# A change to a kernel

A Trainium2 kernel in raw Bass. Each change is traced through the code before it is run; then its result is given, and at the end why.

## The inputs

From the reference program:

~~~python
D_MODEL = 1024
BATCH = 1
SEQ = 512
DEPTH = 1
CHUNK = 64
ROPE_THETA = 10000.0
RMS_EPS = 1e-6
NEG_INF = -1e30
A_HEADS = 8
A_HEAD_DIM = 64
A_WIDTH = A_HEADS * A_HEAD_DIM
IDX_HEADS = 8
IDX_DIM = 64
IDX_ROPE_DIM = 32
TOPK_MAX = 256
SPARSE_Q_BLOCK = 32
B_HEADS = 8
B_NOPE_DIM = 64
B_ROPE_DIM = 32
B_QK_DIM = B_NOPE_DIM + B_ROPE_DIM
B_V_DIM = 64
B_WIDTH = B_HEADS * B_V_DIM
Q_LORA = 384
KV_LORA = 256
DENSE_Q_BLOCK = 128
D_MIX = A_WIDTH + B_WIDTH
IN_SPLITS = (A_WIDTH, A_WIDTH, A_WIDTH, A_WIDTH, IDX_HEADS * IDX_DIM, IDX_DIM, IDX_HEADS,
             Q_LORA, KV_LORA, B_ROPE_DIM, B_WIDTH)
D_IN = 4 * A_WIDTH + IDX_HEADS * IDX_DIM + IDX_DIM + IDX_HEADS + Q_LORA + KV_LORA + B_ROPE_DIM + B_WIDTH
DEPTH_2 = 4
N_MIXERS = 3
BLOCK = 128
N_BUCKETS = 32
MAX_DISTANCE = 128
N_BIAS_CH = 16
DA_HEADS = 8
DA_QK_DIM = 64
DA_V_DIM = 2 * DA_QK_DIM
SB_HEADS = 16
SB_DIM = D_MODEL // SB_HEADS
SW_Q_HEADS = 16
SW_KV_HEADS = 4
SW_DIM = 64
SW_WINDOW = 128
D_FF = 2752
def setup_inputs(seed=0):
    out = dict(first_inputs(seed))
    for name, value in second_inputs(seed + 1).items():
        if name != "x":
            out[name + "_2"] = value
    return out
def setup_inputs(seed=0):
    import zlib
    import numpy as np
    out = dict(_drawn_inputs(seed))
    spreads = {}
    factors = {'norm_gain': 3.956,
     'a_q_norm': 8.0,
     'a_k_norm': 8.0,
     'b_q_latent_norm': 8.0,
     'b_kv_latent_norm': 8.0,
     'b_q_norm': 8.0,
     'b_k_norm': 8.0,
     'sw_sinks_2': 64.0,
     'rel_bias_2': 2.798,
     'attn_norm_2': 8.0,
     'ffn_norm_2': 8.0,
     'da_lambda_2': 8.0,
     'da_subln_2': 8.0,
     'sw_w_qkv_2': 5.435,
     'ffn_conv_b_2': 8.0}
    for name, (base, spread) in spreads.items():
        noise = np.random.default_rng([zlib.crc32(name.encode()), seed]).standard_normal(out[name].shape)
        drawn = base * np.exp(spread * noise) if base else spread * noise
        out[name] = __import__('jax').numpy.asarray(drawn.astype(out[name].dtype))
    for name, factor in factors.items():
        out[name] = (out[name] * factor).astype(out[name].dtype)
    return out
~~~

## The kernel

This version passes the check below. Parts that the changes do not touch are left out, as marked.

~~~python
from contextlib import ExitStack
from itertools import chain as joined
import math
import numpy as np
import concourse.bass as bass
from concourse import mybir
F32 = mybir.dt.float32
F32R = mybir.dt.float32r
ALU = mybir.AluOpType
ACT = mybir.ActivationFunctionType
AX = mybir.AxisListType
P = 128
S = 512
# ... lines 14 to 49 left out
MIXER = ("diff", "stick", "window", "diff")
# ... lines 51 to 71 left out
    def at(self, name, k):
        return self.base.get(name, 0) + k
# ... lines 74 to 101 left out
def some_after(table, unit, first=0):
# ... lines 103 to 106 left out
TILES = KT
QK_V = ("qk", "qk", "v") * 4
PIECES_OF = {"diff": QK_V, "stick": QK_V, "window": ("k", "q", "v", "q", "q", "q")}
SUMS_AHEAD = 2
STARTS = {"diff": (24, 47, 70, 92, 115, 139, 163, 184), "stick": (24, 46, 68, 91, 115, 139, 163, 181),
          "window": (33, 46, 60, 68, 76, 84, 92, 100)}
# ... lines 113 to 119 left out
HI_AT["window"] = {4: (0, 1), 5: (1, 2), 6: (4, 0), 7: (6, 0), 8: (7, 2)}
def plan_stages():
# ... lines 122 to 129 left out
    def mix(mixer):
# ... lines 131 to 138 left out
        elif mixer == "stick":
# ... lines 140 to 171 left out
    stages, at = {}, {}
# ... lines 173 to 177 left out
def piece_ends(stages):
    ends = []
    for name, b in stages.items():
        for j in range(b.totals.get("piece", 0)):
            if name.startswith("mix"):
                ends.append(("pu_ready", b.at("pu_ready", 2 * j + 2)))
            elif name.startswith("down"):
# ... lines 185 to 191 left out
            elif name.startswith("expand"):
                ends.append(("unit_ready", b.at("unit_ready", 8 if name == "expand_kv" else 4 * j + 4)))
            elif name == "heads":
                ends.append(("unit_ready", b.at("unit_ready", 2 * j + 2)) if j % 2 else
                            ("half_used", b.at("half_used", j // 2 + 1)))
            elif name == "index_q":
                ends.append(("unit_ready", b.at("unit_ready", (2, 4, 8)[j])))
            elif name == "gates":
                ends.append(("unit_ready", b.at("unit_ready", GATE_UNITS[("gate", 2 * j + 1)] + 1)))
            elif name == "attn":
# ... lines 202 to 211 left out
class Memory:
    def __init__(self, nc, ctx):
# ... lines 214 to 248 left out
        o = base
        self.q_a = self.at("q_a", [P, TT, 4, P], o)
        self.k_a = self.at("k_a", [P, TT, 4, P], o + 8192)
        self.v_a = self.at("v_a", [P, TT, 4, P], o + 16384)
        self.q_i = self.at("q_i", [P, TT, 4, P], o + 24576)
        self.gate = self.at("gate", [P, KT, S], o + 32768)
        self.k_b = self.at("k_b", [P, B_HEADS, TT, B_QK], o + 49152)
        self.misc = self.at("misc", [P, TT, MISC], o + 61440)
        self.tmp = self.at("tmp", [P, 2048], o + 63104)
        self.misc_f = self.at("misc_f", [P, S], o + 65152)
        self.trig_a = self.at("trig_a", [P, TT, 96], o + 63104)
        self.q_b = self.at("q_b", [P, B_HEADS, TT, B_QK], o + 71296)
        self.rows = self.at("rows", [P, N_ROWS], o + 83584)
        self.turn_a = [self.at(f"turn_a{i}", [P, TT, 2 * A_DIM], o + 84352 + 2048 * i) for i in range(2)]
        self.turn_b = [self.at(f"turn_b{i}", [P, TT, 2 * B_ROPE], o + 45056 + 1024 * i) for i in range(2)]
        self.trig_b = self.at("trig_b", [P, TT, 48], o + 88448)
        self.chunk = self.at("chunk", [P, S], o + 89728)
        self.ss = self.at("ss", [P, 64], o + 91776)
        self.ssv = self.at("ssv", [P, 64], o + 92032)
        self.ssy = self.at("ssy", [P, 64], o + 92288)
        ct_at = [(o + 2048 * k, o + 4096 + 2048 * k, end - 4096 + 2048 * k) for k in range(2)]
        ct_at += [(o + 8192 + 2048 * k, o + 14336 + 2048 * k, o + 71296 + 2048 * k) for k in range(3)]
        self.ct_h = [self.at(f"ct_h{k}", [P, S], at[0], F32R) for k, at in enumerate(ct_at)]
        self.ct_l = [self.at(f"ct_l{k}", [P, S], at[1], F32R) for k, at in enumerate(ct_at)]
        self.csq = [self.at(f"csq{k}", [P, S], at[2]) for k, at in enumerate(ct_at)]
        self.tmp_a = self.at("tmp_a", [P, 2048], o + 32768)
        self.sq_b = [self.at(f"sq_b{i}", [P, 32, B_QK], o + 12288 * i) for i in range(2)]
        self.sq_a = self.at("sq_a", [P, 32, A_DIM], o + 16384)
        self.v_b = self.at("v_b", [P, TT, 512], end - 8192)
        small = self.small
        self.nmax = self.at("nmax", [P, 2, 2, TT], small)
        self.lsum = self.at("lsum", [P, 2, 2, TT], small + 64)
        self.rl = self.at("rl", [P, 2, 2, TT], small + 128)
        self.c1 = self.at("c1", [P, TT], small + 192)
        self.lsink = self.at("lsink", [P, 2, 2, TT], small + 448)
        self.w8 = self.at("w8", [P, 3, 8], small + 224)
        self.wsc = self.at("wsc", [P, TT, 8], small + 320)
        self.latent_scale = self.at("latent_scale", [P, 2, TT], small + 448)
        self.q_norm = self.at("q_norm", [P, 2, 32], small + 512)
        self.kr = self.at("kr", [P, TT, B_ROPE], small + 768)
        xh_at = self.place["xh"]
        self.qp = [self.at(f"qp{i}", [P, S], o + 63104 + 4096 * i) for i in range(2)]
        self.kp = [self.at(f"kp{i}", [P, S], o + 65152 + 4096 * i) for i in range(2)]
        self.kdup = self.at("kdup", [P, TT, P], o + 32768)
        self.kip = self.at("kip", [P, S], o + 34816)
        self.qip = [self.at(f"qip{i}", [P, S], o + 36864 + 2048 * i) for i in range(4)]
        self.ot = [self.at("ot0", [P, S], xh_at + 30720), self.at("ot1", [P, S], self.place["var"])]
        self.acc = [None, self.at("acc1", [P, 256], o + 61440), self.at("acc2", [P, 384], o + 92544),
                    self.at("acc3", [P, 512], self.place["var"])]
        relu_at = [[o + 63104, o + 64128, o + 65664], [o + 67712, o + 20480, o + 22016]]
        self.relu = [[self.at(f"relu{j}{i}", [P, CAUSAL_W[i]], relu_at[j][i - 1]) for i in range(1, TT)]
                     for j in range(2)]
        self.mask = self.at("mask", [P, PACKED], o + 24576)
        assert self.place["xl"] == xh_at + 16384
        self.e_1 = [[self.at(f"e_1{i}{j}", [P, PACKED], xh_at + 10240 * i + 5120 * j) for j in range(2)]
                    for i in range(2)]
        self.at_1 = [self.at(f"at_1{j}", [P, PACKED], xh_at + 20480 + 5120 * j) for j in range(2)]
        self.o1h = [self.at(f"o1h{f}", [P, S], o + 2048 * f, F32R) for f in range(4)] + [
            self.at(f"o1h{4 + f}", [P, S], o + 71296 + 3072 * f, F32R) for f in range(4)]
        self.o1l = [self.at(f"o1l{f}", [P, S], o + 8192 + 2048 * f, F32R) for f in range(4)] + [
            self.at(f"o1l{4 + f}", [P, S], o + 49152 + 3072 * f, F32R) for f in range(4)]
        o = base
        self.oh = self.at("oh", [P, KT, S], o, F32R)
        self.ol = self.at("ol", [P, KT, S], o + 16384, F32R)
        self.qt = [self.at(f"qt{i}", [P, S], o + 32768 + 2048 * i) for i in range(2)]
        self.kt = [self.at(f"kt{i}", [P, S], o + 36864 + 2048 * i) for i in range(2)]
        self.v = [self.at(f"v{i}", [P, TT, 256], o + 40960 + 4096 * i) for i in range(2)]
        self.e = [[self.at(f"e{i}{j}", [P, PACKED], o + 49152 + 10240 * i + 5120 * j) for j in range(2)]
                  for i in range(2)]
        self.aT = [self.at(f"aT{i}", [P, PACKED], o + 69632 + 5120 * i) for i in range(2)]
        self.toep = [self.at(f"toep{i}", [P, 2, S], o + 79872 + 4096 * i) for i in range(2)]
        self.ov = [self.at(f"ov{i}", [P, S], o + 88064 + 2048 * i) for i in range(2)]
        self.od = [self.at(f"od{i}", [P, S], o + 92160 + 2048 * i) for i in range(3)]
        self.z = [self.at(f"z{i}", [P, PACKED], o + 49152 + 5120 * i) for i in range(4)]
        self.sp = [self.at(f"sp{i}", [P, PACKED], o + 69632 + 5120 * i) for i in range(2)]
        self.aT_s = [self.at(f"aT_s{i}", [P, PACKED], o + 79872 + 5120 * i) for i in range(2)]
        self.above = self.at("above", [P, PACKED], o + 90112)
        self.strict = self.at("strict", [P, S], o + 95232)
        self.kd = [self.at(f"kd{g}", [P, 2, S], o + (36864, 40960, 88064, 92160)[g], F32R) for g in range(4)]
        self.qw = [[self.at(f"qw0{j}", [P, S], o + 14336 + 16384 * j, F32R) for j in range(2)],
                   [self.at(f"qw1{j}", [P, S], sq_at + 2048 * j, F32R) for j in range(2)]]
        self.v_w = self.at("v_w", [P, TT, 256], o + 45056)
        self.e_w = [self.at(f"e_w{i}", [P, 896], o + 49152 + 3584 * i) for i in range(4)]
        self.kn = [self.at(f"kn{u}", [P, S], o + 49152 + 3584 * (2 + u)) for u in range(2)]
        self.at_w = [self.at(f"at_w{i}", [P, 896], o + 63488 + 3584 * i) for i in range(2)]
        self.wbias = self.at("wbias", [P, N_CH, 256], o + 70656)
        self.hh = self.at("hh", [P, F_TILES, S], o, F32R)
        self.hl = self.at("hl", [P, F_TILES, S], o + 45056, F32R)
        self.taps = [[self.at(f"taps{i}{j}", [P, S], o + 90112 + 4096 * i + 2048 * j) for j in range(2)]
                     for i in range(2)]
        self.u = [self.at(f"u{j}", [P, S], sq_at + 2048 * j) for j in range(2)]
        assert end <= nc.sbuf_usable_end, (end, nc.sbuf_usable_end)
        def psum(name, width):
            return ctx.enter_context(nc.psum_tensor(name, [P, width], F32))
        self.ring = [psum(f"ring{i}", 512) for i in range(4)]
        self.turn = psum("turn", 1536)
        self.out = psum("out", 512)
        self.ctx = ctx
        self.sem = {}
    def __getitem__(self, name):
        if name not in self.sem:
            self.sem[name] = self.ctx.enter_context(self.nc.semaphore(name))
        return self.sem[name]
    place = {}
    def at(self, name, shape, offset, dt=F32):
        self.place[name] = offset
        return self.nc.alloc_sbuf_tensor_at(name, shape, dt, offset=offset)
    def keep(self, name, shape, dt=F32):
        size = 4 * int(np.prod(shape[1:]))
        t = self.at(name, shape, self.top, dt)
        self.top += -(-size // 32) * 32
        return t
def rearranged(t, pattern, **sizes):
    return t[:].rearrange(pattern, **sizes)
def three_passes(pe, out, w_hi, w_lo, x_hi, x_lo, first, last, weights_stationary=True):
    passes = [(w_hi, x_hi), (w_hi, x_lo), (w_lo, x_hi)]
    if not weights_stationary:
        passes = [(x_hi, w_hi), (x_hi, w_lo), (x_lo, w_hi)]
    for n, (stationary, moving) in enumerate(passes):
        ins = pe.matmul(out, stationary, moving, start=first and n == 0, stop=last and n == 2)
    return ins
def tensor_program(pe, m, st, plan):
    by_vector = vector_pieces(st)
    def wait_piece(b, k):
        p = b.at("piece", k)
        if p in by_vector:
            pe.wait_ge(m["own_lo"], by_vector.index(p) + 1)
        else:
            pe.wait_ge(m["lo_done"], p - sum(v < p for v in by_vector))
    def wait_unit_free(b, k):
        if b.at("unit_taken", k) >= 4:
            pe.wait_ge(m["unit_taken"], b.at("unit_taken", k) - 3)
    def feature_group(slot, half, k, x, out):
        w = slice(k * 256 + half * P, k * 256 + (half + 1) * P)
        return three_passes(pe, out, m.whi[slot][:, w], m.wlo[slot][:, w], *x, k == 0, k == KT - 1)
    def first_piece(b, nb, signal):
        wait_piece(b, 0)
        slot = b.slot("piece", 0, SLOTS)
        out = [m.ring[b.slot("unit_ready", half, 4)][:] for half in range(2)]
        for half in range(2):
            wait_unit_free(b, half)
            for k in range(KT - 1):
                if half == 0:
                    pe.wait_ge(m["xl_ready"], b.at("xl_ready", k + 1 - KT))
                feature_group(slot, half, k, X[k], out[half])
                yield
        pe.wait_ge(m["xl_ready"], b.at("xl_ready", 0))
        for half in range(2):
            feature_group(slot, half, KT - 1, X[KT - 1], out[half]).then_inc(m[signal], 1)
            if half == 0:
                square_sum(nb)
            yield
    def feature_piece(b, j, xs):
        wait_piece(b, j)
        slot = b.slot("piece", j, SLOTS)
        for half in range(2):
            wait_unit_free(b, 2 * j + half)
            out = m.ring[b.slot("unit_ready", 2 * j + half, 4)][:]
            for k in range(KT):
                ins = feature_group(slot, half, k, xs[k], out)
            ins.then_inc(m["unit_ready"], 1)
    def token_group(slot, t, k, out):
        w = slice(k * 256, (k + 1) * 256)
        tok = slice(t * P, (t + 1) * P)
        return three_passes(pe, out[:, (t % 2) * 256:(t % 2 + 1) * 256], m.whi[slot][:, w], m.wlo[slot][:, w],
                            m.xh[:, k, tok], m.xl[:, k, tok], k == 0, k == KT - 1, weights_stationary=False)
    def token_piece(b, j):
# ... lines 416 to 482 left out
    def expand_unit(b, n, j, t, lo, cols, width, tiles, sums=iter(()), first=True, last=True):
# ... lines 484 to 487 left out
        for i, (k, tile) in enumerate(tiles):
            w = slice(k * width + lo, k * width + lo + cols)
            passes = [(m.ct_h[tile], m.whi), (m.ct_h[tile], m.wlo), (m.ct_l[tile], m.whi)]
            for x, weights in passes:
                begins = first and i == 0 and weights is m.whi and x is passes[0][0]
                ends = last and i == len(tiles) - 1 and x is m.ct_l[tile]
                ins = pe.matmul(out, x[:, tok], weights[slot][:, w], start=begins, stop=ends)
# ... lines 495 to 577 left out
        for n, unit in enumerate(GATES):
# ... lines 579 to 585 left out
    def attn(b, ob):
# ... lines 587 to 624 left out
        for s in range(PAIRS + 2):
# ... lines 626 to 635 left out
            elif s == PAIRS:
# ... lines 637 to 790 left out
        for at, to in places:
# ... lines 792 to 885 left out
    def mix_window(b, nb, ob):
        work, starts = Work(project(b, "window", nb), early_out(ob, b, m.ol)), STARTS["window"]
# ... lines 888 to 910 left out
        for t in range(TILES + 2):
# ... lines 912 to 919 left out
            elif t == TILES:
# ... lines 921 to 937 left out
        slot, unit = b.slot("piece", LAST, SLOTS), 2 * LAST
# ... lines 939 to 944 left out
    for name in plan:
# ... lines 946 to 948 left out
        elif name == "gates":
            gates(b)
        elif name == "index_q":
            index_q(b)
        elif name == "heads":
            heads(b)
        elif name.startswith("latents"):
            feature_piece(b, 0, X)
        elif name == "expand_q":
            expand_q(b)
        elif name == "expand_kv":
            expand_kv(b)
        elif name == "attn":
            attn(b, st["w_out"])
        elif name == "w_out":
            residual(b, lambda k: (m.o1h[(k + 4) % KT][:], m.o1l[(k + 4) % KT][:]), (KT,), 2)
        elif name.startswith("mix"):
            run = {"diff": mix_diff, "stick": mix_stick, "window": mix_window}[MIXER[int(name[-1])]]
            run(b, st[f"norm_a{name[-1]}"], st[f"w_o{name[-1]}"])
        elif name.startswith("w_o"):
            residual(b, lambda k: (m.oh[:, k, :], m.ol[:, k, :]), (KT,), 2)
        elif name.startswith("up"):
            up(b, st[f"norm_f{name[-1]}"])
        elif name.startswith("down"):
# ... lines 973 to 976 left out
def pool_program(pool, m, st, n_pieces):
    b = st["attn"]
    by_vector = vector_pieces(st)
    def normalise(p):
        pool.wait_ge(m["rl_ready"], b.at("rl_ready", 2 * p + 2))
        for i in range(TT):
            row = m.e_1[p % 2][1][:, BLOCK_OFF[i]:BLOCK_OFF[i] + CAUSAL_W[i]]
            pool.tensor_scalar(row, row, m.rl[:, p % 2, 1, i:i + 1], None, ALU.mult).then_inc(m["normed_1"], 1)
# ... lines 985 to 1000 left out
    for p in range(1, n_pieces):
        if p == b.at("piece", 3):
            for pair in range(PAIRS):
                normalise(pair)
# ... lines 1005 to 1044 left out
def scalar_program(act, m, d, st, plan, n_pieces, out):
# ... lines 1046 to 1081 left out
        n, at, groups = ROOTS[name]
# ... lines 1083 to 1099 left out
        unit = m.ring[b.slot("unit_ready", u, 4)]
# ... lines 1101 to 1129 left out
        for u, unit in enumerate((2, 3, 6, 7)):
# ... lines 1131 to 1188 left out
    def heads(b):
        def take(u):
            x, t = (m.k_a, m.q_a, m.v_a)[u // 4], u % 4
            act.wait_ge(m["unit_ready"], b.at("unit_ready", u + 1))
            act.activation(x[:, t], m.ring[b.slot("unit_ready", u, 4)][:].rearrange("p (f c) -> p f c", c=P), ACT.Copy,
                           scale=m.rtok[:, t:t + 1]).then_inc(m["unit_taken"], 1)
# ... lines 1195 to 1203 left out
        take(0)
        take(1)
        split_hi(b, 3)
        take(2)
        take(3)
# ... lines 1209 to 1211 left out
        take(4)
        take(5)
        split_hi(b, 5)
        take(6)
        take(7)
# ... lines 1217 to 1219 left out
        take(8)
        take(9)
        split_hi(b, 7)
        take(10)
        take(11)
# ... lines 1225 to 1259 left out
    def hi_at(b, mixer, step, place):
        for j, where in HI_AT[mixer].items():
            if where == (step, place):
                split_hi(b, j)
# ... lines 1264 to 1269 left out
    def mix_diff(b, layer):
# ... lines 1271 to 1275 left out
        for t in range(TILES + 2):
            hi_at(b, "diff", t, 0)
# ... lines 1278 to 1290 left out
                    load_bias(t + 2)
            hi_at(b, "diff", t, 1)
            if 1 <= t < TILES + 1:
                h = t - 1
                act.wait_ge(m["o_taken"], b.at("o_taken", h + 1))
                if h >= 2:
                    act.wait_ge(m["osum_done"], b.at("osum_done", h - 1))
                act.activation(m.sq[:, h % 2, :], m.od[h % 3][:], ACT.Square).then_inc(m["osq_ready"], 1)
            hi_at(b, "diff", t, 2)
            if 1 <= t < TILES + 1:
                h = t - 1
                act.wait_ge(m["ov_ready"], b.at("ov_ready", h + 1))
                act.activation(m.ov[h % 2][:], m.ov[h % 2][:], ACT.Ln).then_inc(m["oln_ready"], 1)
                act.wait_ge(m["oln_ready"], b.at("oln_ready", h + 1))
                act.activation(m.ov[h % 2][:], m.ov[h % 2][:], ACT.Exp, scale=-0.5).then_inc(m["ors_ready"], 1)
    def take_out(b, t):
        act.wait_ge(m["pv_done"], b.at("pv_done", t + 1))
        act.activation(m.oh[:, t, :], m.out[:], ACT.Copy).then_inc(m["oh_ready"], 1)
    def mix_stick(b):
        act.dma_start(m.strict[:], d["strict"]).then_inc(m["strict_landed"], 16)
        split_hi(b, 2)
        def softplus(h):
            t, j = divmod(h, 2)
            sp = m.sp[j][:]
            act.wait_ge(m["su_taken"], b.at("su_taken", 8 * t + 7 + j))
            if h >= 2:
                act.wait_ge(m["arg_ready"], b.at("arg_ready", h - 1))
            act.activation(sp, m.z[h % 4][:], ACT.Abs).then_inc(m["absed"], 1)
            act.wait_ge(m["absed"], b.at("absed", h + 1))
            act.activation(sp, sp, ACT.Exp, scale=-1.0).then_inc(m["expabs"], 1)
            act.wait_ge(m["expabs"], b.at("expabs", h + 1))
            act.activation(sp, sp, ACT.Ln, bias=1.0).then_inc(m["lned"], 1)
        def above_zero(h):
            act.wait_ge(m["su_taken"], b.at("su_taken", 8 * (h // 2) + 7 + h % 2))
            act.wait_ge(m["scanned"], b.at("scanned", TT * h))
            act.activation(m.above[:], m.z[h % 4][:], ACT.Relu).then_inc(m["above_ready"], 1)
        def weights(h):
            act.wait_ge(m["turned"], b.at("turned", h + 1))
            if h >= 2:
                act.wait_ge(m["pv_done"], b.at("pv_done", h // 2))
            act.activation(m.aT_s[h % 2][:], m.turn[:, 0:PACKED], ACT.Exp).then_inc(m["at_ready"], 1)
        for t in range(TILES + 1):
            hi_at(b, "stick", t, 0)
            if t >= 1:
                if t < TILES:
                    above_zero(2 * t - 1)
                weights(2 * t - 2)
            if t < TILES:
                softplus(2 * t)
                above_zero(2 * t)
            if 1 <= t < SUMS_AHEAD:
                weights(2 * t - 1)
            hi_at(b, "stick", t, 1)
            if t < TILES:
                softplus(2 * t + 1)
            if t >= SUMS_AHEAD:
                weights(2 * t - 1)
            if t == TILES - 1:
                above_zero(2 * t + 1)
            if t >= 1:
                take_out(b, t - 1)
            hi_at(b, "stick", t, 2)
    def mix_window(b):
        for q in range(4):
            src = bass.AP(tensor=d["band_store"].tensor, offset=4 * q * P * 384 + P - 1,
                          ap=[[383, P], [P * 384, 4], [1, 256]])
            act.dma_start(m.wbias[:, 4 * q:4 * q + 4, :], src).then_inc(m["wbias_landed"], 16)
        def keys_high(g):
            act.wait_ge(m["pu_taken"], b.at("pu_taken", g // 2 + 1))
            for to in range(2):
                act.activation(m.kd[g][64 * to:64 * to + 64, 0, :], m.kn[g // 2][64 * (g % 2):64 * (g % 2) + 64, :],
                               ACT.Copy).then_inc(m["k_high"], 1)
        def queries_high(t):
            act.wait_ge(m["pu_taken"], b.at("pu_taken", WINDOW_Q_UNIT[t] + 1))
            if t >= 2:
                act.wait_ge(m["su_ready"], b.at("su_ready", 8 * t - 8))
            for j in range(2):
                half = slice(64 * j, 64 * j + 64)
                act.activation(m.qw[t % 2][j][half, :], m.qt[t % 2][half, :], ACT.Copy).then_inc(m["q_high"], 1)
        split_hi(b, 2)
# ... lines 1371 to 1377 stand in the diff
                act.wait_ge(m["pv_done"], b.at("pv_done", t))
            act.activation(m.at_w[0][:], m.turn[:, 0:896], ACT.Copy).then_inc(m["at_ready"], 1)
        for t in range(TILES + 2):
            hi_at(b, "window", t, 0)
            if t < TILES:
                for i in range(TT):
                    tile_exps(b, t, i, lambda j: m.e_w[2 * (t % 2) + j], BAND_W, BAND_OFF)
# ... lines 1385 to 1402 stand in the diff
            act.preload_act_table_set("natural_log_exp_and_others")
        for g in range(4):
            for c in range(parts):
                if not (mixer and g == 0):
                    split_hi(b, g * parts + c + 2)
            for k in (2 * g, 2 * g + 1):
                act.wait_ge(m["unit_taken"], b.at("unit_taken", k + 1))
                if gain is not None:
                    split_x(b, k, gain)
                    square(b, k)
                elif k == KT - 1:
                    last_end(b, st["norm_last"], st["final"])
                else:
                    square(b, k)
                    act.activation(m.h[:, k, :], m.h[:, k, :], ACT.Copy,
                                   scale=m.cols[:, C_FINAL + k:C_FINAL + k + 1]).then_inc(m["gained"], 1)
    def last_end(b, nb, fb):
        k = KT - 1
        for half, tok in enumerate(TOKENS):
            act.wait_ge(m["unit_taken"], b.at("unit_taken", k + 1 + half))
            act.wait_ge(m["sq_added"], b.at("sq_added", k - 2))
            act.activation(m.sq[:, k % 2, tok], m.h[:, k, tok], ACT.Square).then_inc(m["sq_ready"], 1)
            act.activation(m.h[:, k, tok], m.h[:, k, tok], ACT.Copy,
                           scale=m.cols[:, C_FINAL + k:C_FINAL + k + 1]).then_inc(m["gained"], 1)
            act.wait_ge(m["sq_summed"], nb.at("sq_summed", half + 1))
            act.activation(m.y[:, tok], m.out[:, tok], ACT.Ln, bias=m.eps[:], scale=1.0 / D).then_inc(m["lnv_ready"], 1)
            act.wait_ge(m["lnv_ready"], nb.at("lnv_ready", half + 1))
            act.activation(m.y[:, tok], m.y[:, tok], ACT.Exp, scale=-0.5).then_inc(m["rs_ready"], 1)
        act.wait_ge(m["out_ready"], fb.at("out_ready", len(RESULT) + 2))
        act.dma_start(out[:, RESULT[1], TOKENS[1]], m.h[:, RESULT[1], TOKENS[1]]).then_inc(m["out_stored"], 16)
    def up(b):
        act.preload_act_table_set("silu_and_others")
        for t in range(UP_PIECES):
            split_hi(b, t + 2)
            act.wait_ge(m["conv_cols"], b.at("conv_cols", t + 1))
            cols, taps = m.conv[t % 2], m.taps[t % 2]
            rows = HALF if t == LAST else P
            for g in range(1 if t == LAST else 2):
                act.wait_ge(m["unit_taken"], b.at("unit_taken", 2 * t + (2 if t == LAST else g + 1)))
                act.activation(taps[g][:], m.u[g][:], ACT.Identity, scale=cols[:, 4 * g + 2:4 * g + 3],
                               bias=cols[:, 4 * g + 3:4 * g + 4]).then_inc(m["tap2"], 1)
            act.wait_ge(m["tap0"], b.at("tap0", 2 * t + 1))
            act.activation(taps[0][0:rows, :], taps[0][0:rows, :], ACT.Silu).then_inc(m["silu"], 1)
    FIRST = {"index_q": index_q, "latents_q": latents_q, "expand_q": expand_q, "latents_kv": latents_kv,
             "expand_kv": expand_kv, "heads": heads, "gates": gates, "attn": attn}
    for name in plan:
        b = st[name]
        layer = int(name[-1]) if name[-1].isdigit() else None
        if name == "first":
            first(b)
        elif name.startswith("norm") and name != "norm_last":
            norm(b)
        elif name in FIRST:
            FIRST[name](b)
        elif name == "w_out":
            residual(b, 1, C_ATTN)
        elif name.startswith("mix"):
            if MIXER[layer] == "diff":
                mix_diff(b, layer)
            elif MIXER[layer] == "stick":
                mix_stick(b)
            else:
                mix_window(b)
        elif name.startswith("w_o"):
            residual(b, 1, C_FFN + KT * layer, mixer=True)
        elif name.startswith("up"):
            up(b)
        elif name.startswith("down"):
            residual(b, len(DOWN_K), None if layer == N_LAYERS - 1 else C_ATTN + KT * (layer + 1))
def vector_program(dve, m, st, plan):
    class Steps:
        n = 0
        def done(self, ins):
            ins.then_inc(m["dve_step"], 1)
            self.n += 1
        def settle(self):
            dve.wait_ge(m["dve_step"], self.n)
    own = Steps()
    by_vector = vector_pieces(st)
    def chain(ins):
# ... lines 1483 to 1553 left out
        n, at, groups = ROOTS[name]
# ... lines 1555 to 1561 left out
        n, at, groups = ROOTS[name]
# ... lines 1563 to 1578 left out
        for table, at in zip(tables, gains):
# ... lines 1580 to 1627 left out
        at = ROOTS[name][1]
# ... lines 1629 to 1711 left out
        for n, unit in enumerate(GATES):
# ... lines 1713 to 1742 left out
    def attn(b):
# ... lines 1744 to 1757 left out
        def normalise(p):
            dve.wait_ge(m["rl_ready"], b.at("rl_ready", 2 * p + 1))
            for i in range(TT):
                row = m.e_1[p % 2][0][:, BLOCK_OFF[i]:BLOCK_OFF[i] + CAUSAL_W[i]]
                dve.tensor_scalar(row, row, m.rl[:, p % 2, 0, i:i + 1], None, ALU.mult).then_inc(m["normed"], 1)
# ... lines 1763 to 1780 left out
        for s in range(PAIRS + 3):
# ... lines 1782 to 1788 left out
            if s < PAIRS:
                take_reciprocal(s, 0)
                normalise(s)
# ... lines 1792 to 1807 left out
    def take_qk_v(b, unit, factor):
# ... lines 1809 to 1815 left out
        elif n % 2 == 0:
# ... lines 1817 to 1880 left out
        dve.wait_ge(m["oh_ready"], b.at("oh_ready", t + 1))
        dve.tensor_tensor(m.ol[:, t, :], m.out[:], m.oh[:, t, :].bitcast(F32), ALU.subtract).then_inc(m["ol_ready"], 1)
    def mix_stick(b):
        take_qk_v(b, 0, 0.125)
        take_qk_v(b, 1, 0.125)
        dve.wait_ge(m["strict_landed"], 16)
        def sums(h):
            z, sp = m.z[h % 4], m.sp[h % 2]
            dve.wait_ge(m["lned"], b.at("lned", h + 1))
            dve.wait_ge(m["above_ready"], b.at("above_ready", h + 1))
            for i in range(TT):
                at = slice(BLOCK_OFF[i], BLOCK_OFF[i] + CAUSAL_W[i])
                dve.tensor_tensor_scan(sp[:, at][:, ::-1], m.above[:, at][:, ::-1], sp[:, at][:, ::-1], 0.0,
                                       ALU.add, ALU.add).then_inc(m["scanned"], 1)
            dve.wait_ge(m["scanned"], b.at("scanned", TT * h + TT))
            dve.tensor_tensor(z[:], z[:], sp[:], ALU.subtract).then_inc(m["arg_ready"], 1)
        for t in range(TILES + 2):
            if SUMS_AHEAD <= t < TILES + 1:
                sums(2 * t - 2)
            if t < TILES:
                if t >= 2:
                    dve.wait_ge(m["turned"], b.at("turned", 2 * t - 2))
                for i in range(TT):
                    for j in range(2):
                        u, n = 8 * t + 2 * i + j, CAUSAL_W[i]
                        dve.wait_ge(m["su_ready"], b.at("su_ready", u + 1))
                        dve.tensor_tensor(m.z[(2 * t + j) % 4][:, BLOCK_OFF[i]:BLOCK_OFF[i] + n], m.ring[2 + j][:, 0:n],
                                          m.strict[:, S - n:S], ALU.add).then_inc(m["su_taken"], 1)
                if t == TILES - 1:
                    take_qk_v(b, 3 * t + 1, 0.125)
                take_qk_v(b, 3 * t + 2, 0.125)
            if 2 <= t != TILES:
                take_low(b, t - 2)
            if 1 <= t < SUMS_AHEAD:
                sums(2 * t - 2)
            if 1 <= t < TILES + 1:
                sums(2 * t - 1)
            if t == TILES:
                take_low(b, t - 2)
            if t < TILES:
                take_qk_v(b, 3 * t + 3, 0.125)
            if t < TILES - 2:
                take_qk_v(b, 3 * t + 4, 0.125)
    def mix_window(b):
        def take(unit):
            if unit >= 12:
                return
            if unit == 4:
                take_rtok(b)
            if unit in (4, 5):
                take_v(b, unit, m.v_w, unit - 4)
            elif unit >= 2:
                take_feature(b, unit, m.qt[unit % 2], -0.125)
            else:
                take_feature(b, unit, m.kn[unit], 1.0)
        def keys_low(g):
            dve.wait_ge(m["k_high"], b.at("k_high", 2 * g + 2))
            half = slice(64 * (g % 2), 64 * (g % 2) + 64)
            for to in range(2):
                dve.tensor_tensor(m.kd[g][64 * to:64 * to + 64, 1, :], m.kn[g // 2][half, :],
                                  m.kd[g][half, 0, :].bitcast(F32), ALU.subtract).then_inc(m["k_low"], 1)
        def queries_low(t):
            dve.wait_ge(m["q_high"], b.at("q_high", 2 * t + 2))
            for j in range(2):
                half, other = slice(64 * j, 64 * j + 64), slice(64 - 64 * j, 128 - 64 * j)
                dve.tensor_tensor(m.qw[t % 2][j][other, :], m.qt[t % 2][half, :],
                                  m.qw[t % 2][j][half, :].bitcast(F32), ALU.subtract).then_inc(m["q_low"], 1)
        def normalise(t):
            dve.wait_ge(m["exped"], b.at("exped", 8 * t + 8))
            dve.wait_ge(m["sunk"], b.at("sunk", 2 * t + 2))
            dve.tensor_tensor(m.lsum[:, t % 2, :, :], m.lsum[:, t % 2, :, :], m.lsink[:, t % 2, :, :],
                              ALU.add).then_inc(m["lsum"], 1)
            dve.wait_ge(m["lsum"], b.at("lsum", t + 1))
            dve.reciprocal(m.rl[:, t % 2, :, :], m.lsum[:, t % 2, :, :]).then_inc(m["rl_ready"], 1)
            dve.wait_ge(m["rl_ready"], b.at("rl_ready", t + 1))
            for i in range(TT):
                row = m.e_w[2 * (t % 2)][:, BAND_OFF[i]:BAND_OFF[i] + BAND_W[i]]
                dve.tensor_scalar(row, row, m.rl[:, t % 2, 0, i:i + 1], None, ALU.mult).then_inc(m["normed"], 1)
        def weights_1(t):
            dve.wait_ge(m["turned"], b.at("turned", 2 * t + 2))
# ... lines 1961 to 1969 stand in the diff
            if t < TILES:
                if t >= 2:
                    dve.wait_ge(m["turned"], b.at("turned", 2 * t - 2))
                for i in range(TT):
                    for j in range(2):
                        u, (lo, n) = 8 * t + 2 * i + j, BAND[i]
                        dve.wait_ge(m["su_ready"], b.at("su_ready", u + 1))
                        dve.tensor_tensor_reduce(m.e_w[2 * (t % 2) + j][:, BAND_OFF[i]:BAND_OFF[i] + n],
                                                 m.ring[2 + j][:, 0:n], m.wbias[:, 2 * t + j, 256 - n:256], 1.0,
                                                 m.neg_sinks[:, 2 * t + j:2 * t + j + 1], ALU.add, ALU.min,
# ... lines 1980 to 2001 stand in the diff
    def piece_low(p):
        slot = p % SLOTS
        dve.wait_ge(m["hi_done"], p)
        dve.tensor_tensor(m.wlo[slot][:], m.raw[slot][:], m.whi[slot][:].bitcast(F32),
                          ALU.subtract).then_inc(m["own_lo"], 1)
    def last_residual(b, nb):
        chain(dve.memset(m.eps[:], EPS))
        for k in range(KT - 1):
            wait_unit(b, k)
            dve.tensor_tensor(m.h[:, k, :], ring(b, k)[:], m.h[:, k, :], ALU.add).then_inc(m["unit_taken"], 1)
            if k >= 1:
                add_square(b, k - 1)
        k = KT - 1
        add_square(b, k - 1)
        for half, tok in enumerate(TOKENS):
            wait_unit(b, k + half)
            dve.tensor_tensor(m.h[:, k, tok], ring(b, k + half)[:, 0:S // 2], m.h[:, k, tok],
                              ALU.add).then_inc(m["unit_taken"], 1)
            dve.wait_ge(m["sq_ready"], b.at("sq_ready", k + half + 1))
            dve.wait_ge(m["sq_added"], b.at("sq_added", k - 1))
            dve.tensor_tensor(m.var[:, tok], m.var[:, tok], m.sq[:, k % 2, tok], ALU.add).then_inc(m["sq_added"], 1)
            dve.wait_ge(m["lnv_ready"], nb.at("lnv_ready", half + 1))
            dve.tensor_scalar(m.var[:, tok], m.out[:, tok], 1.0 / D, EPS, ALU.mult, ALU.add).then_inc(m["var_ready"], 1)
            y, r = m.y[:, tok], m.r[:, tok]
            dve.wait_ge(m["var_ready"], nb.at("var_ready", half + 1))
            dve.wait_ge(m["rs_ready"], nb.at("rs_ready", half + 1))
            dve.scalar_tensor_tensor(r, y, -0.5, m.var[:, tok], ALU.mult, ALU.mult).then_inc(m["newton"], 1)
            dve.wait_ge(m["newton"], nb.at("newton", 2 * half + 1))
            dve.tensor_tensor(r, r, y, ALU.mult).then_inc(m["newton"], 1)
            dve.wait_ge(m["newton"], nb.at("newton", 2 * half + 2))
            dve.scalar_tensor_tensor(r, r, 1.5, y, ALU.add, ALU.mult).then_inc(m["r_ready"], 1)
            dve.wait_ge(m["r_ready"], nb.at("r_ready", half + 1))
            dve.wait_ge(m["gained"], b.at("gained", KT + half))
            for tiles in RESULT:
                x = m.h[:, tiles, tok]
                dve.tensor_tensor(x, x, r.unsqueeze(1).broadcast_to([P, tiles.stop - tiles.start, S // 2]),
                                  ALU.mult).then_inc(m["out_ready"], 1)
    def residual(b, gain):
        for k in range(KT + 1):
            if k < KT:
                wait_unit(b, k)
                dve.tensor_tensor(m.h[:, k, :], ring(b, k)[:], m.h[:, k, :], ALU.add).then_inc(m["unit_taken"], 1)
            if k == 3 and b.at("piece", 3) in by_vector:
                piece_low(b.at("piece", 3))
            if k >= 1:
                split_lo(b, k - 1, gain)
            if k >= 1:
                add_square(b, k - 1)
    def conv_tap(b, n, g, y, shift, tap):
        cols = m.conv[n // 2 % 2]
        signal, before = (("tap1", "tap2"), ("tap0", "tap1"))[shift - 1]
        dve.wait_ge(m[before], b.at(before, n + 1))
        dve.scalar_tensor_tensor(y[:, shift:S], m.u[g][:, 0:S - shift], cols[:, tap:tap + 1], y[:, shift:S],
                                 ALU.mult, ALU.add).then_inc(m[signal], 1)
    def up(b, layer):
        for t in range(UP_PIECES):
            cols, taps = m.conv[t % 2], m.taps[t % 2]
            at = C_CONV + 8 * (F_TILES * layer + t)
            dve.wait_ge(m["unit_ready"], b.at("unit_ready", 2 * t + 1))
            dve.tensor_scalar(cols[:], m.cols[:, at:at + 8], 1.0, None, ALU.mult).then_inc(m["conv_cols"], 1)
            if t == LAST:
                last_up(b, taps)
                return
            for g in range(2):
                wait_unit(b, 2 * t + g)
                dve.tensor_tensor(m.u[g][:], ring(b, 2 * t + g)[:], m.r[:], ALU.mult).then_inc(m["unit_taken"], 1)
            dve.wait_ge(m["conv_cols"], b.at("conv_cols", t + 1))
            for g in range(2):
                conv_tap(b, 2 * t + g, g, taps[g], 1, 4 * g + 1)
            for g in range(2):
                conv_tap(b, 2 * t + g, g, taps[g], 2, 4 * g)
            dve.wait_ge(m["tap0"], b.at("tap0", 2 * t + 2))
            dve.wait_ge(m["silu"], b.at("silu", t + 1))
            y = taps[1]
            dve.tensor_tensor(y[:], taps[0][:], y[:], ALU.mult).then_inc(m["hid"], 1)
            dve.wait_ge(m["hid"], b.at("hid", t + 1))
            dve.tensor_scalar(m.hh[:, t, :], y[:], 1.0, None, ALU.mult).then_inc(m["hh_ready"], 1)
            dve.wait_ge(m["hh_ready"], b.at("hh_ready", t + 1))
            dve.tensor_tensor(m.hl[:, t, :], y[:], m.hh[:, t, :].bitcast(F32), ALU.subtract).then_inc(m["hl_ready"], 1)
    def last_up(b, taps):
# ... lines 2082 to 2100 left out
    for name in plan:
# ... lines 2102 to 2105 left out
        elif name.startswith("norm") and name != "norm_last":
            norm(b)
        elif name in FIRST:
            FIRST[name](b)
        elif name == "w_out":
            residual(b, C_ATTN)
        elif name.startswith("mix"):
            if MIXER[layer] == "diff":
                mix_diff(b, layer)
            elif MIXER[layer] == "stick":
# ... lines 2116 to 2118 left out
        elif name.startswith("w_o"):
            residual(b, C_FFN + KT * layer)
        elif name.startswith("up"):
            up(b, layer)
        elif name.startswith("down"):
# ... lines 2124 to 2181 left out
def mixer_pieces(mixer, w):
    if mixer == "window":
# ... lines 2184 to 2192 left out
def weight_pieces(x):
# ... lines 2194 to 2208 left out
    for l in range(N_LAYERS):
        name = {"diff": "da", "stick": "sb", "window": "sw"}[MIXER[l]]
# ... lines 2211 to 2265 left out
    before = (i[None] < i[:, None]).astype(np.float32)
# ... lines 2267 to 2270 left out
    row = lambda *names: np.concatenate([np.ravel(x[n]) for n in names])[None]
# ... lines 2272 to 2287 left out
~~~

## The check

Each version is built for the chip and then run in the instruction-level simulator with its race detector on. The run must end, and the outputs must be finite and agree with the reference within bounds. A version can fail by a data race, a semaphore race, a deadlock, NaN or inf, wrong values, a read of memory that it has not written, or a refusal by the build. The simulator fills memory that was never written with NaN and refuses most reads of bytes that still belong to an earlier tile.

## Change 1, to the kernel above

~~~diff
--- before.py
+++ after.py
@@ -1371,7 +1371,6 @@
         keys_high(0)
         queries_high(0)
         split_hi(b, 3)
-        keys_high(1)
         def weights(t):
             act.wait_ge(m["turned"], b.at("turned", 2 * t + 1))
             if t >= 1:
@@ -1385,18 +1384,19 @@
                 for j in range(2):
                     act.activation(m.lsink[:, t % 2, j, :], m.nmax[:, t % 2, j, :], ACT.Exp,
                                    bias=m.sinks[:, 2 * t + j:2 * t + j + 1]).then_inc(m["sunk"], 1)
+            if t + 1 < TILES and t != 1:
+                queries_high(t + 1)
             if t == 0:
+                keys_high(1)
+            hi_at(b, "window", t, 1)
+            if 1 <= t < TILES + 1:
+                weights(t - 1)
+            if 2 <= t:
+                take_out(b, t - 2)
+            if t == 1:
+                queries_high(2)
                 keys_high(2)
                 keys_high(3)
-            hi_at(b, "window", t, 1)
-            if t + 1 < TILES and t != 1:
-                queries_high(t + 1)
-            if 2 <= t:
-                take_out(b, t - 2)
-            if 1 <= t < TILES + 1:
-                weights(t - 1)
-            if t == 1:
-                queries_high(t + 1)
             hi_at(b, "window", t, 2)
     def residual(b, parts, gain, mixer=False):
         if parts > 1:
@@ -1961,9 +1961,10 @@
             if t >= 1:
                 dve.wait_ge(m["pv_done"], b.at("pv_done", t))
             dve.tensor_copy(m.at_w[1][:], m.turn[:, 0:896]).then_inc(m["at_1_ready"], 1)
-        for unit in range(3):
-            take(unit)
+        take(0)
         keys_low(0)
+        take(1)
+        take(2)
         queries_low(0)
         dve.wait_ge(m["wbias_landed"], 64)
         for t in range(TILES + 2):
@@ -1980,22 +1981,25 @@
                                                  m.nmax[:, t % 2, j, i:i + 1]).then_inc(m["su_taken"], 1)
             if t == 0:
                 take(3)
+                queries_low(1)
+                normalise(0)
+                take(4)
                 keys_low(1)
-            if t == 1:
+            elif t == 1:
                 take(5)
-            if 1 <= t < TILES + 1:
-                normalise(t - 1)
-            if t < TILES and t != 1:
-                take(t + 5 if t else 4)
-            if t == 0:
+                normalise(1)
+                weights_1(0)
+                take(6)
+                queries_low(2)
                 keys_low(2)
                 keys_low(3)
-                queries_low(1)
-            if t == 1:
-                take(6)
-            if 1 <= t < TILES - 1:
-                queries_low(t + 1)
-            if 1 <= t < TILES + 1:
+            elif t < TILES:
+                take(t + 5)
+                normalise(t)
+                if t < TILES - 1:
+                    queries_low(t + 1)
+                weights_1(t - 1)
+            elif t == TILES:
                 weights_1(t - 1)
             if 2 <= t:
                 take_low(b, t - 2)
~~~

### Trace

1. The hunks, in order.
 - ScalarE prologue: `keys_high(1)` removed. It reads `kn[0]`, writes `kd[1]`, increments `k_high`.
 - ScalarE loop: `queries_high(t + 1)` moves ahead of `hi_at(b, "window", t, 1)`. `keys_high(1)` goes to t = 0. `keys_high(2)` and `keys_high(3)` move from t = 0 to t = 1, after `queries_high(2)`. `weights(t - 1)` now precedes `take_out(b, t - 2)`.
 - VectorE prologue: `keys_low(0)` now sits between `take(0)` and `take(1)`.
 - VectorE loop: `normalise(t)` runs in trip t instead of t + 1. `take(6)` comes after `weights_1(0)`. `keys_low(2)` and `keys_low(3)` move from t = 0 to t = 1. Among the buffers touched: `e_w`, `kn`, `kd`, `qw`, `rl`, `lsum`, `at_w`.

2. VectorE prologue. `keys_low(0)` waits `k_high` at 2·0+2 = 2. ScalarE's `keys_high(0)` waits `pu_taken` for one unit, which `take(0)` supplies, and increments `k_high` twice. Could `take(1)` be needed first? `kn[g // 2]` for g = 0 is `kn[0]`, filled by unit 0. This closes.

3. `keys_high(1)` at t = 0. It reads `kn[0]`. Who else writes those bytes? `kn[u]` is placed at `o + 49152 + 3584 * (2 + u)` and `e_w[i]` at `o + 49152 + 3584 * i`. Thus `kn[0]` starts where `e_w[2]` does, at o+56320, and `kn[1]` where `e_w[3]` does, at o+59904. A `kn` tile takes 512·4 = 2048 bytes of an `e_w` tile's 3584. Trip t = 1 writes `e_w[2 * (t % 2) + j]`, which is `e_w[2]` and `e_w[3]`.
 For `keys_high(1)` the order holds: `keys_low(1)` in VectorE's t = 0 branch waits `k_high` at 4, so both ScalarE reads finish before VectorE enters t = 1. VectorE's own reads of `kn[0]` also precede its t = 1 writes on one strict FIFO.

4. Semaphore progress at t = 0. VectorE issues the eight `tensor_tensor_reduce` calls, `take(3)`, then `queries_low(1)`, waiting `q_high` at 4. ScalarE gets there after tile 0's exps and `sunk`, with `queries_high(1)` asking for unit 3, already taken. `normalise(0)` waits `exped` at 8 and `sunk` at 2, both issued before `queries_high(1)`. `take(4)` and `keys_low(1)` follow. No cycle appears among the printed lines; the tensor engine's projection schedule is left out.

5. `keys_high(2)` and `keys_high(3)` at t = 1. Both read `m.kn[g // 2]` = `kn[1]`. Does anything preserve `kn[1]` until then? VectorE's trip 1 begins with `dve.tensor_tensor_reduce(m.e_w[2 * (t % 2) + j][:, BAND_OFF[i]:BAND_OFF[i] + n], ...`; for j = 1 that is `e_w[3]`, the bytes of `kn[1]`. ScalarE's trip 1 runs `tile_exps` on `e_w[3]` before it reaches `keys_high(2)`. Before the change, `keys_low(2)` and `keys_low(3)` in t = 0 made VectorE wait `k_high` up to 8 and issue its own reads before entering t = 1. That protection left with the move.
 So `kn[1]` holds tile 1's biased scores, then their exponentials, when `keys_high(2)` copies it into `kd[2]`. The keys of groups 2 and 3 are lost on every schedule. By the copied halves, two 128-row tiles per group, these serve the later tiles; `keys_low(2)` subtracts from the same overwritten tile and cannot recover them.

6. Is the late read at least ordered after the writers of `e_w[3]`? ScalarE's in-place exps come first. `queries_high(2)` waits `pu_taken` for its query unit; the value of `WINDOW_Q_UNIT[2]` is left out, but the pieces ("k","q","v","q",...) put the third query unit at 6. VectorE gives `take(6)` after `normalise(1)`, which waits `exped` at 16. So ScalarE's exps are ordered before its key read. VectorE's score writes are ordered through `su_taken`.

7. One more writer of `e_w[3]` must be looked for. `normalise(t)` computes reciprocals for both heads, yet scales only `e_w[2 * (t % 2)]` by `rl[:, t % 2, 0, ...]`. ScalarE's `weights` is a plain `ACT.Copy` from `turn`, and VectorE's `weights_1` a plain `tensor_copy`. The second head's scaling therefore lies with another engine. `pool_program` does exactly this in the first attention: it waits `rl_ready` and multiplies `e_1[p % 2][1]` in place, counting `normed_1`. The window's Pool lines are left out, so this is by elimination.
 With that, for t = 1 Pool needs `rl_ready` = 2, given inside `normalise(1)`, before it writes `e_w[3]`. ScalarE is released for `keys_high(2)` by `take(6)`, a little later on VectorE. Between lies only `weights_1(0)`, which waits `turned` at 2, tile 0's transposes. Nothing there waits on Pool's tile 1 scaling. VectorE's `keys_low(2)` waits `k_high` at 6, which says nothing of Pool either. The Trainium skill's overview page states that engines are independent and synchronise only through semaphores, so Pool's write and the reads of `kn[1]` by VectorE are unordered.

8. Remaining places. `normalise(t)` one trip earlier rewrites `rl[:, t % 2]`: at t = 2 VectorE has waited `turned` at 2·2−2 = 2, so tile 0's transposes, hence its scaling, are over. `keys_high(3)` writes `kd[3]` at o+92160 and `keys_high(2)` writes `kd[2]` at o+88064; `wbias` begins at o+70656 with 16·256·4 = 16384 bytes, ending at o+87040, so no overlap arises. `take_out` after `weights`: `weights(t - 1)` waits `pv_done` at t − 1 for the tile being replaced, and `take_out(t - 2)` waits `pv_done` at t − 1 too; both are met by the same tile, no circle.
 Reaching t = 2: scores use `kd[1]`, already prepared at t = 0.

9. Weighing. The certain fault is that `kn[1]` is overwritten by tile 1's `e_w[3]` before `keys_high(2)` and `keys_low(2)` read it. During the run, on VectorE the same late reads overlap the second head's in-place scaling of `e_w[3]` with no semaphore between, and a race detector meets this at t = 1, well before outputs are compared. A data race is the first expected failure, with the overwritten `kn[1]` as the fallback if the unseen scaling is ordered.

Verdict before the run: it fails with a data race (chance of passing: 4 in 100).

### Result

The version failed with a data race.

~~~text
RaceCondition: Single-core race (core 0)
WRITE(e_w2_219) without proper synchronization with prior op READ(kn0_221) which is DVE instruction #1536, but this WRITE is only synchronized with DVE instructions through #1533.
Prior Instruction I-7418 : DVE TensorTensor out=[dt.float32r@kd1_209_set+66048:[[1024, 64], [1, 512]]] in=[dt.float32@kn0_221_set+32768:[[512, 64], [1, 512]], dt.float32@kd1_209_set+65536:[[1024, 64], [1, 512]]] op=AluOpType.subtract  update:S[k_low]++1
Current Instruction I-7420 : DVE TENSOR_TENSOR_REDUCE_ADD_MIN wait:S[su_ready]>=137 out=[dt.float32@e_w2_219_set:[[896, 128], [1, 128]], dt.float32@nmax_123_set+8:[[16, 128], [1, 1]]] in=[dt.float32@ring2_set:[[512, 128], [1, 128]], dt.float32@wbias_225_set+640:[[4096, 128], [1, 128]], dt.float32@neg_sinks_69_set+2:[[16, 128], [1, 1]], 1] isa_opcode=174 verify=True op_name=TENSOR_TENSOR_REDUCE_ADD_MIN rd1_en=True subdim=0 shape=CustomDveShape.TTSS imm2=0.0 row=1 perf_max=0 stateful=False 
~~~

## Trying a fix

VectorE's own instruction #1536, the second subtraction of `keys_low(1)`, reads `kn[0]`; trip 1's first score write into `e_w[2]` follows on the same engine. Both tiles start at o+56320. The write is ordered only through #1533, so queue order, on which step 3 relied, does not count. The change put `keys_low(1)` after `queries_low(1)`, so the wait for `su_ready` 137 no longer covers it, likely because the scores wait on `q_low`. A repair must wait on `k_low` before trip 1. Behind it stands step 5's fault: groups 2 and 3 read `kn[1]` after `e_w[3]` replaced it. Those four calls must return to trip 0, and a single wait for all eight `k_low` increments after them covers both tiles.

~~~diff
--- before.py
+++ after.py
@@ -1389,4 +1389,6 @@
             if t == 0:
                 keys_high(1)
+                keys_high(2)
+                keys_high(3)
             hi_at(b, "window", t, 1)
             if 1 <= t < TILES + 1:
@@ -1396,6 +1398,4 @@
             if t == 1:
                 queries_high(2)
-                keys_high(2)
-                keys_high(3)
             hi_at(b, "window", t, 2)
     def residual(b, parts, gain, mixer=False):
@@ -1986,4 +1986,7 @@
                 take(4)
                 keys_low(1)
+                keys_low(2)
+                keys_low(3)
+                dve.wait_ge(m["k_low"], b.at("k_low", 8))
             elif t == 1:
                 take(5)
@@ -1992,6 +1995,4 @@
                 take(6)
                 queries_low(2)
-                keys_low(2)
-                keys_low(3)
             elif t < TILES:
                 take(t + 5)
~~~

Four groups give two `k_low` increments each, so 8 proves that every VectorE read of `kn` is over; `keys_low(3)` has also waited for `k_high` 8, which covers ScalarE. The wait needs only work already issued: `take(1)` supplies `pu_taken` 2, and ScalarE's trip 0 runs all its key copies without waiting on trip 1. What remains is the reordered `normalise` and `weights_1` against tensor and Pool lines that are left out, where another race or a deadlock could show. Chance of passing: 83 in 100.

The patched version passed the check.

The run confirms that the patched version passes the check; it was not run on a chip. Two phrases are too strong: "A repair must wait on `k_low`" and "must return to trip 0". Placing `kn` clear of `e_w`, if the memory has room, is another place to mend. The patch cures both overlaps but gives up moving groups 2 and 3 to trip 1. What tensor scores wait on was guessed; no run tested wait or moves alone.

## Why change 1 failed

The deciding rule comes from the message: queue order on one engine does not count as synchronisation for this pair.

In the passing kernel `queries_low(1)` followed all key reads. Likely the tensor engine's wait on `q_low` carried them into `su_ready`; those lines are left out. In the changed kernel `q_low` alone does not set the limit: the six instructions of `normalise(0)` stand between `queries_low(1)` and the key reads, so #1533 comes after `queries_low(1)`, and a later signal carried the order that far.

On a chip, the Trainium skill's Vector engine page measures a same-engine read-after-write; this pair is write-after-read, so no chip failure is inferred for it.

The trace in hindsight. The class is right, but by a wrong pair: the message names VectorE twice, not Pool and `kn[1]`. Step 3 found the deciding overlay, then closed it.

Step 3 is false in its last sentence, which took "on one strict FIFO" as enough for VectorE's own reads; what it says of ScalarE's reads stands.

Step 9 is false where it takes "the same late reads overlap the second head's in-place scaling" as what the detector meets; it stopped earlier, at trip 1's first score write.

Step 5's overwritten `kn[1]` follows from the code, but no run showed it alone; the patched version lacks it, since its reads are back in trip 0.

Step 7's Pool scaling rests on left-out lines, as does step 6's `WINDOW_Q_UNIT[2]`; the results do not settle them.

To carry over. When reads of a buffer overlaid on another are moved later, check every later writer of those bytes, including writes by the same VectorE, for a semaphore wait that covers the moved read; queue order alone did not satisfy this checker. See also that the read still comes before the write, since no wait restores a value already overwritten.
